# First RMS norm: new order of work on ScalarE and VectorE, and half of the first weight tile's residual split moved to GpSimd

A Trainium2 kernel in raw Bass, reviewed for correctness before it was run.

## The reference

~~~python
import jax, jax.numpy as jnp
from jax import lax
import numpy as np
import math
D_MODEL = 1024
BATCH = 1
SEQ = 256
DEPTH = 2
N_EVEN = (DEPTH + 1) // 2
N_ODD = DEPTH // 2
A_WIDTH = D_MODEL // 2
A_GROUP = 128
A_GROUPS = A_WIDTH // A_GROUP
A_CHUNK = 128
LN_EPS = 1e-5
B_WIDTH = D_MODEL // 2
B_HEAD = 64
B_HEADS = B_WIDTH // B_HEAD
LORA_W = 64
LORA_A = 64
LORA_G = 128
GN_EPS = 64e-5
SHIFT_W = 3 * B_WIDTH + LORA_W + LORA_A + LORA_G
EVEN_IN = 2 * A_WIDTH + SHIFT_W
C_HEAD = 64
C_HEADS = D_MODEL // C_HEAD
C_PATTERNS = ((128, 1), (512, 4), (2048, 16))
Q_BLOCK = 128
NEG_INF = -1e30
D_FF = 2816
CONV_WIDTH = 3
RMS_EPS = 1e-6
def rmsnorm(x, g):
    xf = x.astype(jnp.float32)
    y = xf * lax.rsqrt(jnp.mean(xf * xf, axis=-1, keepdims=True) + RMS_EPS)
    return (y * g.astype(jnp.float32)).astype(x.dtype)
def shift_prev(h):
    return jnp.pad(h, ((0, 0), (1, 0), (0, 0)))[:, :-1]
def chunked_spatial_gating(u, v, ln_g, ln_b, w_s, b_s):
    bsz, t_len, _ = v.shape
    vf = v.astype(jnp.float32)
    mean = jnp.mean(vf, axis=-1, keepdims=True)
    var = jnp.mean(jnp.square(vf - mean), axis=-1, keepdims=True)
    vn = (vf - mean) * lax.rsqrt(var + LN_EPS) * ln_g.astype(jnp.float32) + ln_b.astype(jnp.float32)
    vc = vn.reshape(bsz, t_len // A_CHUNK, A_CHUNK, A_GROUPS, A_GROUP)
    causal = jnp.tril(jnp.ones((A_CHUNK, A_CHUNK), jnp.float32))
    mixed = jnp.einsum('gts,bnsgc->bntgc', w_s.astype(jnp.float32) * causal, vc)
    mixed = mixed + b_s.astype(jnp.float32).T[None, None, :, :, None]
    return u * mixed.reshape(bsz, t_len, A_WIDTH).astype(u.dtype)
def rwkv7_time_mix(p, mu, w0, w2, a0, a2, g2, k_k, k_a, r_k, gn_g, gn_b):
    bsz, t_len, _ = p.shape
    p = p + (shift_prev(p) - p) * mu
    cuts = np.cumsum([B_WIDTH, B_WIDTH, B_WIDTH, LORA_W, LORA_A])
    r, k, v, lw, la, lg = jnp.split(p, [int(c) for c in cuts], axis=-1)
    w = -jax.nn.softplus(-(w0 + jnp.tanh(lw) @ w2)) - 0.5
    decay = jnp.exp(-jnp.exp(w.astype(jnp.float32)))
    a = jax.nn.sigmoid(a0 + la @ a2)
    g = jax.nn.sigmoid(lg) @ g2
    def heads(z):
        return z.reshape(bsz, t_len, B_HEADS, B_HEAD).astype(jnp.float32)
    kk = heads(k * k_k)
    kk = kk * lax.rsqrt(jnp.maximum(jnp.sum(kk * kk, -1, keepdims=True), 1e-24))
    k = k * (1.0 + (a - 1.0) * k_a)
    rh, kh, vh, ah, wh = heads(r), heads(k), heads(v), heads(a), decay.reshape(bsz, t_len, B_HEADS, B_HEAD)
    def step(S, inp):
        r_t, w_t, k_t, v_t, kk_t, a_t = inp
        sa = jnp.einsum('bhvk,bhk->bhv', S, -kk_t)
        S = (S * w_t[:, :, None, :] + sa[..., None] * (kk_t * a_t)[:, :, None, :]
             + v_t[..., None] * k_t[:, :, None, :])
        return S, jnp.einsum('bhvk,bhk->bhv', S, r_t)
    tm = lambda z: jnp.swapaxes(z, 0, 1)
    S0 = jnp.zeros((bsz, B_HEADS, B_HEAD, B_HEAD), jnp.float32)
    _, o = lax.scan(step, S0, (tm(rh), tm(wh), tm(kh), tm(vh), tm(kk), tm(ah)))
    o = tm(o)
    mean = jnp.mean(o, -1, keepdims=True)
    var = jnp.mean(jnp.square(o - mean), -1, keepdims=True)
    o = ((o - mean) * lax.rsqrt(var + GN_EPS) * gn_g.reshape(B_HEADS, B_HEAD).astype(jnp.float32)
         + gn_b.reshape(B_HEADS, B_HEAD).astype(jnp.float32))
    bonus = jnp.sum(rh * kh * r_k.astype(jnp.float32), -1, keepdims=True) * vh
    out = (o + bonus).reshape(bsz, t_len, B_WIDTH).astype(p.dtype)
    return out * g
def dilated_attention(q, k, v):
    bsz, t_len = q.shape[:2]
    qf = q.astype(jnp.float32) * (C_HEAD ** -0.5)
    kf = k.astype(jnp.float32)
    vf = v.astype(jnp.float32)
    def block(t0):
        qb = lax.dynamic_slice_in_dim(qf, t0, Q_BLOCK, axis=1)
        i = t0 + jnp.arange(Q_BLOCK)
        outs, lses = [], []
        for window, dil in C_PATTERNS:
            j = jnp.arange(window // dil + 1)
            pos = i[:, None] - dil * j[None, :]
            valid = pos >= 0
            idx = jnp.maximum(pos, 0)
            kg = jnp.take(kf, idx, axis=1)
            vg = jnp.take(vf, idx, axis=1)
            s = jnp.einsum('bihd,bijhd->bhij', qb, kg)
            s = jnp.where(valid[None, None], s, NEG_INF)
            lse = jax.nn.logsumexp(s, axis=-1)
            pr = jnp.exp(s - lse[..., None])
            outs.append(jnp.einsum('bhij,bijhd->bihd', pr, vg))
            lses.append(lse)
        wts = jax.nn.softmax(jnp.stack(lses), axis=0)
        wts = jnp.transpose(wts, (0, 1, 3, 2))[..., None]
        return jnp.sum(wts * jnp.stack(outs), axis=0)
    starts = jnp.arange(t_len // Q_BLOCK) * Q_BLOCK
    ob = lax.map(block, starts)
    out = jnp.swapaxes(ob, 0, 1).reshape(bsz, t_len, C_HEADS * C_HEAD)
    return out.astype(q.dtype)
def conv_glu_ffn(h, w_up, conv_w, conv_b, w_down):
    z = h @ w_up
    z1 = shift_prev(z)
    z2 = shift_prev(z1)
    z = conv_w[0] * z2 + conv_w[1] * z1 + conv_w[2] * z + conv_b
    gate, val = jnp.split(z, 2, axis=-1)
    return (jax.nn.silu(gate) * val) @ w_down
def first_inputs(seed: int = 0) -> dict:
    key = jax.random.key(seed)
    cnt = [0]
    def nk():
        cnt[0] += 1
        return jax.random.fold_in(key, cnt[0])
    def nrm(shape, scale):
        return scale * jax.random.normal(nk(), shape, jnp.float32)
    def gain(shape):
        return 1.0 + 0.02 * jax.random.normal(nk(), shape, jnp.float32)
    def unif(shape, lo, hi):
        return jax.random.uniform(nk(), shape, jnp.float32, lo, hi)
    D, E, O = D_MODEL, N_EVEN, N_ODD
    return {
        "x": nrm((BATCH, SEQ, D), 1.0),
        "ev_norm": gain((E, D)),
        "ev_w_in": nrm((E, D, EVEN_IN), D ** -0.5),
        "ev_ln_g": gain((E, A_WIDTH)),
        "ev_ln_b": nrm((E, A_WIDTH), 0.02),
        "ev_w_s": nrm((E, A_GROUPS, A_CHUNK, A_CHUNK), A_CHUNK ** -0.5),
        "ev_b_s": gain((E, A_GROUPS, A_CHUNK)),
        "ev_mu": unif((E, SHIFT_W), 0.0, 1.0),
        "ev_w0": unif((E, B_WIDTH), -6.5, -1.5),
        "ev_w2": nrm((E, LORA_W, B_WIDTH), 0.5 * LORA_W ** -0.5),
        "ev_a0": nrm((E, B_WIDTH), 0.1),
        "ev_a2": nrm((E, LORA_A, B_WIDTH), 0.5 * LORA_A ** -0.5),
        "ev_g2": nrm((E, LORA_G, B_WIDTH), LORA_G ** -0.5),
        "ev_k_k": 0.85 + nrm((E, B_WIDTH), 0.02),
        "ev_k_a": gain((E, B_WIDTH)),
        "ev_r_k": nrm((E, B_HEADS, B_HEAD), 0.1),
        "ev_gn_g": gain((E, B_WIDTH)),
        "ev_gn_b": nrm((E, B_WIDTH), 0.02),
        "ev_w_out": nrm((E, D, D), D ** -0.5),
        "od_norm": gain((O, D)),
        "od_w_qkv": nrm((O, D, 3 * D), D ** -0.5),
        "od_w_out": nrm((O, D, D), D ** -0.5),
        "ff_norm": gain((DEPTH, D)),
        "ff_w_up": nrm((DEPTH, D, 2 * D_FF), D ** -0.5),
        "ff_conv_w": nrm((DEPTH, CONV_WIDTH, 2 * D_FF), CONV_WIDTH ** -0.5),
        "ff_conv_b": nrm((DEPTH, 2 * D_FF), 0.02),
        "ff_w_down": nrm((DEPTH, D_FF, D), D_FF ** -0.5),
        "final_norm": gain((D,)),
    }
def first_block(x, ev_norm, ev_w_in, ev_ln_g, ev_ln_b, ev_w_s, ev_b_s, ev_mu, ev_w0, ev_w2,
              ev_a0, ev_a2, ev_g2, ev_k_k, ev_k_a, ev_r_k, ev_gn_g, ev_gn_b, ev_w_out,
              od_norm, od_w_qkv, od_w_out, ff_norm, ff_w_up, ff_conv_w, ff_conv_b, ff_w_down,
              final_norm):
    bsz, t_len, _ = x.shape
    for layer in range(DEPTH):
        j = layer // 2
        if layer % 2 == 0:
            h = rmsnorm(x, ev_norm[j])
            p = h @ ev_w_in[j]
            y_a = chunked_spatial_gating(p[..., :A_WIDTH], p[..., A_WIDTH:2 * A_WIDTH],
                                         ev_ln_g[j], ev_ln_b[j], ev_w_s[j], ev_b_s[j])
            y_b = rwkv7_time_mix(p[..., 2 * A_WIDTH:], ev_mu[j], ev_w0[j], ev_w2[j], ev_a0[j],
                                 ev_a2[j], ev_g2[j], ev_k_k[j], ev_k_a[j], ev_r_k[j],
                                 ev_gn_g[j], ev_gn_b[j])
            x = x + jnp.concatenate([y_a, y_b], axis=-1) @ ev_w_out[j]
        else:
            h = rmsnorm(x, od_norm[j])
            qkv = (h @ od_w_qkv[j]).reshape(bsz, t_len, 3, C_HEADS, C_HEAD)
            y = dilated_attention(qkv[:, :, 0], qkv[:, :, 1], qkv[:, :, 2])
            x = x + y @ od_w_out[j]
        x = x + conv_glu_ffn(rmsnorm(x, ff_norm[layer]), ff_w_up[layer], ff_conv_w[layer],
                             ff_conv_b[layer], ff_w_down[layer])
    return rmsnorm(x, final_norm)
N_MIXERS = 2
N_HEADS = 8
HEAD_DIM = D_MODEL // N_HEADS
ATTN_WIDTH = N_HEADS * HEAD_DIM
BLOCK = 256
TOPK_BLOCKS = 3
QUERY_CHUNK = 32
D_FF_2 = int(math.ceil((8 * D_MODEL / 3) / 256) * 256)
N_ATTN_LAYERS = (DEPTH + 1) // 2
N_CONV_LAYERS = DEPTH // 2
EPS = 1e-6
def rms_norm(x, gain):
    xf = x.astype(jnp.float32)
    y = xf * lax.rsqrt(jnp.mean(xf * xf, axis=-1, keepdims=True) + EPS)
    return (y * gain.astype(jnp.float32)).astype(x.dtype)
def modulate(x, gain, shift, scale):
    return rms_norm(x, gain) * (1 + scale[:, None, :]) + shift[:, None, :]
def moba_attention(h, w_qkv, w_o, q_gain, k_gain):
    B, S, _ = h.shape
    qkv = (h @ w_qkv).reshape(B, S, 3, N_HEADS, HEAD_DIM).transpose(2, 0, 3, 1, 4)
    q = rms_norm(qkv[0], q_gain) * (HEAD_DIM ** -0.5)
    k = rms_norm(qkv[1], k_gain)
    v = qkv[2]
    n_blocks = -(-S // BLOCK)
    pad = n_blocks * BLOCK - S
    kp = jnp.pad(k, ((0, 0), (0, 0), (0, pad), (0, 0)))
    vp = jnp.pad(v, ((0, 0), (0, 0), (0, pad), (0, 0)))
    k_blocks = kp.reshape(B, N_HEADS, n_blocks, BLOCK, HEAD_DIM)
    v_blocks = vp.reshape(B, N_HEADS, n_blocks, BLOCK, HEAD_DIM)
    k_mean = jnp.mean(k_blocks.astype(jnp.float32), axis=3).astype(k.dtype)
    n_sel = min(TOPK_BLOCKS, n_blocks)
    bi = jnp.arange(B)[:, None, None, None]
    hi = jnp.arange(N_HEADS)[None, :, None, None]
    blk_ids = jnp.arange(n_blocks)
    def chunk(ci):
        q0 = ci * QUERY_CHUNK
        nb = q0 // BLOCK
        qc = lax.dynamic_slice_in_dim(q, q0, QUERY_CHUNK, axis=2)
        k_own = lax.dynamic_slice_in_dim(kp, nb * BLOCK, BLOCK, axis=2)
        v_own = lax.dynamic_slice_in_dim(vp, nb * BLOCK, BLOCK, axis=2)
        route = jnp.einsum('bhqd,bhnd->bhqn', qc, k_mean).astype(jnp.float32)
        route = jnp.where(blk_ids < nb, route, -jnp.inf)
        _, idx = lax.top_k(route, n_sel)
        k_sel = k_blocks[bi, hi, idx]
        v_sel = v_blocks[bi, hi, idx]
        qpos = q0 + jnp.arange(QUERY_CHUNK)
        kpos = nb * BLOCK + jnp.arange(BLOCK)
        s_own = jnp.einsum('bhqd,bhkd->bhqk', qc, k_own).astype(jnp.float32)
        s_own = jnp.where(kpos[None, :] <= qpos[:, None], s_own, -jnp.inf)
        s_sel = jnp.einsum('bhqd,bhqjkd->bhqjk', qc, k_sel).astype(jnp.float32)
        slot_ok = jnp.arange(n_sel) < nb
        s_sel = jnp.where(slot_ok[:, None], s_sel, -jnp.inf)
        s_sel = s_sel.reshape(B, N_HEADS, QUERY_CHUNK, n_sel * BLOCK)
        p = jax.nn.softmax(jnp.concatenate([s_own, s_sel], axis=-1), axis=-1).astype(v.dtype)
        p_own = p[..., :BLOCK]
        p_sel = p[..., BLOCK:].reshape(B, N_HEADS, QUERY_CHUNK, n_sel, BLOCK)
        return (jnp.einsum('bhqk,bhkd->bhqd', p_own, v_own)
                + jnp.einsum('bhqjk,bhqjkd->bhqd', p_sel, v_sel))
    o = lax.map(chunk, jnp.arange(S // QUERY_CHUNK))
    o = o.transpose(1, 0, 3, 2, 4).reshape(B, S, ATTN_WIDTH)
    return o @ w_o
def short_conv(h, w_in, conv_w, w_out):
    S = h.shape[1]
    b_gate, c_gate, u = jnp.split(h @ w_in, 3, axis=-1)
    u = c_gate * u
    up = jnp.pad(u, ((0, 0), (CONV_WIDTH - 1, 0), (0, 0)))
    y = sum(conv_w[j] * up[:, j:j + S] for j in range(CONV_WIDTH))
    return (b_gate * y) @ w_out
def swiglu(h, w_gate_up, w_down):
    g, u = jnp.split(h @ w_gate_up, 2, axis=-1)
    return (jax.nn.silu(g) * u) @ w_down
def second_inputs(seed: int = 0) -> dict:
    key = jax.random.key(seed)
    ks = jax.random.split(key, 16)
    f32 = jnp.float32
    nrm = lambda k, shape, s: (jax.random.normal(k, shape, f32) * s)
    return {
        "x": nrm(ks[0], (BATCH, SEQ, D_MODEL), 1.0),
        "c": nrm(ks[1], (BATCH, D_MODEL), 1.0),
        "w_ada": nrm(ks[2], (DEPTH, D_MODEL, 6 * D_MODEL), 0.5 * D_MODEL ** -0.5),
        "b_ada": nrm(ks[3], (DEPTH, 6 * D_MODEL), 0.02),
        "norm_mix": 1.0 + nrm(ks[4], (DEPTH, D_MODEL), 0.02),
        "norm_ffn": 1.0 + nrm(ks[5], (DEPTH, D_MODEL), 0.02),
        "w_qkv": nrm(ks[6], (N_ATTN_LAYERS, D_MODEL, 3 * ATTN_WIDTH), D_MODEL ** -0.5),
        "w_o": nrm(ks[7], (N_ATTN_LAYERS, ATTN_WIDTH, D_MODEL), ATTN_WIDTH ** -0.5),
        "q_gain": 1.0 + nrm(ks[8], (N_ATTN_LAYERS, HEAD_DIM), 0.02),
        "k_gain": 1.0 + nrm(ks[9], (N_ATTN_LAYERS, HEAD_DIM), 0.02),
        "w_in": nrm(ks[10], (N_CONV_LAYERS, D_MODEL, 3 * D_MODEL), D_MODEL ** -0.5),
        "conv_w": nrm(ks[11], (N_CONV_LAYERS, CONV_WIDTH, D_MODEL), CONV_WIDTH ** -0.5),
        "w_out": nrm(ks[12], (N_CONV_LAYERS, D_MODEL, D_MODEL), D_MODEL ** -0.5),
        "w_gate_up": nrm(ks[13], (DEPTH, D_MODEL, 2 * D_FF_2), D_MODEL ** -0.5),
        "w_down": nrm(ks[14], (DEPTH, D_FF_2, D_MODEL), D_FF_2 ** -0.5),
    }
def second_block(x, c, w_ada, b_ada, norm_mix, norm_ffn, w_qkv, w_o, q_gain, k_gain,
              w_in, conv_w, w_out, w_gate_up, w_down):
    sc = jax.nn.silu(c)
    for i in range(DEPTH):
        mod = sc @ w_ada[i] + b_ada[i]
        sh_m, sc_m, g_m, sh_f, sc_f, g_f = jnp.split(mod, 6, axis=-1)
        h = modulate(x, norm_mix[i], sh_m, sc_m)
        j = i // N_MIXERS
        if i % N_MIXERS == 0:
            y = moba_attention(h, w_qkv[j], w_o[j], q_gain[j], k_gain[j])
        else:
            y = short_conv(h, w_in[j], conv_w[j], w_out[j])
        x = x + g_m[:, None, :] * y
        h = modulate(x, norm_ffn[i], sh_f, sc_f)
        x = x + g_f[:, None, :] * swiglu(h, w_gate_up[i], w_down[i])
    return x
def setup_inputs(seed=0):
    out = dict(first_inputs(seed))
    for name, value in second_inputs(seed + 1).items():
        if name != "x":
            out[name + "_2"] = value
    return out
def reference(
    x, ev_norm, ev_w_in, ev_ln_g, ev_ln_b, ev_w_s, ev_b_s, ev_mu, ev_w0, ev_w2, ev_a0, ev_a2,
    ev_g2, ev_k_k, ev_k_a, ev_r_k, ev_gn_g, ev_gn_b, ev_w_out, od_norm, od_w_qkv, od_w_out,
    ff_norm, ff_w_up, ff_conv_w, ff_conv_b, ff_w_down, final_norm, c_2, w_ada_2, b_ada_2,
    norm_mix_2, norm_ffn_2, w_qkv_2, w_o_2, q_gain_2, k_gain_2, w_in_2, conv_w_2, w_out_2,
    w_gate_up_2, w_down_2,
):
    x = first_block(
        x, ev_norm, ev_w_in, ev_ln_g, ev_ln_b, ev_w_s, ev_b_s, ev_mu, ev_w0, ev_w2, ev_a0,
        ev_a2, ev_g2, ev_k_k, ev_k_a, ev_r_k, ev_gn_g, ev_gn_b, ev_w_out, od_norm, od_w_qkv,
        od_w_out, ff_norm, ff_w_up, ff_conv_w, ff_conv_b, ff_w_down, final_norm,
    )
    return second_block(
        x, c_2, w_ada_2, b_ada_2, norm_mix_2, norm_ffn_2, w_qkv_2, w_o_2, q_gain_2, k_gain_2,
        w_in_2, conv_w_2, w_out_2, w_gate_up_2, w_down_2,
    )
_drawn_inputs = setup_inputs
def setup_inputs(seed=0):
    import zlib
    import numpy as np
    out = dict(_drawn_inputs(seed))
    spreads = {}
    factors = {'ev_ln_g': 6.084,
     'ev_ln_b': 5.54,
     'ev_b_s': 4.177,
     'ev_w2': 7.608,
     'ev_a0': 3.474,
     'ev_k_k': 8.0,
     'ev_k_a': 7.139,
     'ev_gn_g': 7.647,
     'ev_gn_b': 6.885,
     'od_norm': 8.0,
     'ff_norm': 3.044,
     'ff_conv_b': 3.024,
     'norm_mix_2': 4.675,
     'norm_ffn_2': 6.736,
     'q_gain_2': 8.0,
     'k_gain_2': 8.0}
    for name, (base, spread) in spreads.items():
        noise = np.random.default_rng([zlib.crc32(name.encode()), seed]).standard_normal(out[name].shape)
        drawn = base * np.exp(spread * noise) if base else spread * noise
        out[name] = __import__('jax').numpy.asarray(drawn.astype(out[name].dtype))
    for name, factor in factors.items():
        out[name] = (out[name] * factor).astype(out[name].dtype)
    return out
~~~

## The kernel before

This version passed the check below.

Parts that the change does not touch are left out, as marked.

~~~python
from contextlib import ExitStack
import numpy as np
import concourse.bass as bass
from concourse import mybir
F32 = mybir.dt.float32
U32 = mybir.dt.uint32
F32R = mybir.dt.float32r
ALU = mybir.AluOpType
ACT = mybir.ActivationFunctionType
AX = mybir.AxisListType.X
D = 1024
T = 256
FF = 2816
NK = 8
NF = FF // 128
NS = 2
SLOT = 4096
NB = 4
HALF = 2048
KAPPA = float(np.exp(-0.5))
NEG = -1e30
FIRST = [("up0", 0), ("qkv", 0), ("up1", 0), ("qkv2", 2), ("up2", 0), ("cin", 1, 0), ("up3", 0)]
C_ID, C_ONE, C_BLK, C_HM = 0, 128, 256, 384
C_BOD = 392
C_BMO = C_BOD + 384
C_UI = C_BMO + 384
C_US = C_UI + 128
C_CEN = C_US + 128
# ... lines 29 to 32 left out
NC = C_Y64 + 6 * 64
# ... lines 34 to 78 left out
TWO = [(n, q) for n in range(2) for q in range(2)]
CIN_PART = (1, 2, 0)
REST = [("AK", 0), ("AK", 1), ("RB", 0), ("RB", 1), ("RK", 0), ("RK", 1)]
ADA_AT = [
# ... lines 83 to 89 left out
MOD_Q = {0: 0, 1: 1, 3: 2, 4: 3}
OD = [("s", 0), ("p", 0), ("keys", 7), ("s", 1), ("p", 1), ("v", 0), ("wh", 0),
# ... lines 92 to 99 left out
MO = [("wh", 0), ("one", 0), ("wl", 0), ("ks", 0), ("kn", 0), ("on", 0), ("wh", 1), ("wl", 1),
# ... lines 101 to 115 left out
LATER = {4: [8, 9], 6: [18, 19, 20, 21]}
HELD = sum(LATER.values(), [])
AT_ONCE = [n for n in range(24) if n not in HELD]
# ... lines 119 to 150 left out
ADA = ada_order()
# ... lines 152 to 158 left out
SUM_AT = sum_order()
# ... lines 160 to 237 left out
def bank_plan():
    P = Banks()
# ... lines 240 to 368 left out
def program(nc, A, consts, out):
    with ExitStack() as ctx:
        def sb(name, cols, dt=F32, rows=128):
            return ctx.enter_context(nc.sbuf_tensor(name, [rows, cols], dt))
        def part(scope, name, cols, dt=F32):
            return scope.enter_context(nc.sbuf_tensor(name, [128, cols], dt))
# ... lines 375 to 389 left out
        WHI = [sb(f"whi{i}", HALF, F32R)[:, :] for i in range(NB)]
        WLO = [sb(f"wlo{i}", HALF, F32R)[:, :] for i in range(NB)]
        X = c3(sb("x", 2 * D)[:, :], 2)
        XN = c3(sb("xn", 2 * D)[:, :], 2)
        YT = [c3(sb(f"y{i}", NK * T, F32R)[:, :], NK) for i in ("hi", "lo")]
        CT = sb("consts_sb", NC)
        COL = sb("cols", 6 * 128 + 8)
        MODC = sb("modc", 2 * 4 * 8)
        SM = sb("small", 192)
        ONE_R32 = sb("one_r", 128, F32R)[:, :]
        NORM = ExitStack()
        TMPS = [part(NORM, f"tmp{i}", 512)[:, :] for i in range(2)]
        NORM.close()
        AHI, ALO = (sb(f"ada{i}", 512, F32R)[:, :] for i in ("hi", "lo"))
        MIX, PRE, SOLVE = ExitStack(), ExitStack(), ExitStack()
        RW = part(MIX, "mix", 32 * 256)
        HT0 = [c3(part(PRE, f"h{i}", NK * T, F32R)[:, :], NK) for i in ("hi", "lo")]
        PR = part(PRE, "pre", 25 * 256)
        PRE.close()
        SV = part(SOLVE, "solve", 45 * 256)
# ... lines 410 to 412 left out
        AR = part(ctx, "arena", 36 * 256)
        GBT = part(ctx, "gates", 16 * 256)
        ACC = [part(ctx, f"acc{i}", 512) for i in range(2)]
        ATT = part(ctx, "att", 96)
        ROWT = part(ctx, "rows", 512)
        MG = part(ctx, "mgain", 32)[:, :].rearrange("p (l q k) -> p l q k", l=2, q=2)
        PS = [ctx.enter_context(nc.psum_tensor(f"ps{i}", [128, 512], F32)) for i in range(8)]
# ... lines 420 to 429 left out
        S = Sems(lambda name: ctx.enter_context(nc.semaphore(name)))
# ... lines 431 to 479 left out
        AHEAD = NB - 1
# ... lines 481 to 501 left out
        def first_piece(x, p):
            return x[:, 1024 * p:1024 * p + 1024]
        def first_hi(e, p):
            e.wait_ge(S["ring0"], landed[0])
            e.activation(first_piece(WHI[0], p), first_piece(ring[0], p), ACT.Copy).then_inc(S[("w_hi0", "w_hi")[p]], 1)
        def first_lo(e, p):
            e.wait_ge(S[("w_hi0", "w_hi")[p]], 1)
            e.tensor_tensor(first_piece(WLO[0], p), first_piece(ring[0], p), first_piece(WHI[0], p).bitcast(F32),
# ... lines 510 to 528 left out
        PRS = [PR[:, 4224 + 128 * t:4352 + 128 * t] for t in range(7)]
# ... lines 530 to 559 left out
        OMU = sm(14)
        st6, mv = sm(12), sm(8)
        SC, RQ = sm(8), sm(16)
        KR = sm(16).rearrange("p (j n h) -> p j n h", j=2, n=2)
        XF = XN.rearrange("p n c -> p (n c)")
        LNG, LNB, WS, BS = XF[:, 0:512], XF[:, 512:1024], XF[:, 1024:1536], XF[0:1, 1536:2048]
        W2A, G2 = PR[:, 5312:5824], PR[:, 5824:6336]
        Rm, Km, Vm, Am, KKm = (c3(rw(4 * i, 1024), 4) for i in range(5))
        VT = rw(20, 1024).rearrange("p (n c) -> p n c", n=2)
        GATE, P1, P2 = c3(rw(24, 1024), 4), c3(rw(28, 1024), 4), Vm
        W0 = c3(PR[:, 0:1024], 4)
        EP = PR[:, 0:1032].rearrange("p (j n t) -> p j n t", j=4, n=2)
        TMP = c3(PR[:, 1088:2112], 4)
        SS = PR[:, 2112:3144].rearrange("p (j n t) -> p j n t", j=4, n=2)
        LOR = c3(PR[:, 3200:3712], 2)
        EMS = [x.rearrange("p (j n t) -> p j n t", j=2, n=2) for x in TMPS]
        EM = [EMS[j // 2][:, j % 2] for j in range(4)]
        VN = [PR[:, 3200 + 512 * n:3712 + 512 * n] for n in range(2)]
        MX = c3(XF[:, 0:1024], 4)
        MIXED = [("lora", LOR, 12, 0), ("k", Km, 4, 0), ("k", Km, 4, 1), ("r", Rm, 0, 0), ("r", Rm, 0, 1),
# ... lines 580 to 595 left out
        SA = [PR[:, 2112 + 512 * n:2624 + 512 * n] for n in range(2)]
        S0 = c3(sv(41, 256), 4)
        BTok, KTok = TMPS
        OSQ = [c3(PR[:, 512 * n:512 * n + 512], 4) for n in range(2)]
        OP = [c3(PR[:, 5312 + 512 * n:5824 + 512 * n], 4) for n in range(2)]
        ORS = [c3(PR[:, 1088 + 512 * n:1600 + 512 * n], 4) for n in range(2)]
        REST_OF = {"AK": (AKm, Kt, At, C_US), "RB": (RBm, Bt, Rt, C_UI), "RK": (RKm, Kt, Rt, C_UI)}
# ... lines 603 to 609 left out
        GB = [[GBT[:, 1024 * (2 * l + f):1024 * (2 * l + f) + 1024] for f in range(2)] for l in range(2)]
        modc = MODC[:, :].rearrange("p (l q k) -> p l q k", l=2, q=4)
        AW = c3(area(16, 4096), NK)
        FN = area(24, 1024)
        FX = [area(4 * n, 1024) for n in range(2)]
        QT, KT = c3(area(0, 2048), NK), c3(area(8, 2048), NK)
        VV = area(16, 2048).rearrange("p (n c) -> p n c", n=2)
        smx = [AR[:, 6144 + 384 * i:6528 + 384 * i] for i in range(4)]
        pts = [AR[:, 7680 + 384 * i:8064 + 384 * i] for i in range(4)]
        CG, CV = c3(area(0, 1024), 4), c3(area(4, 1024), 4)
        pairs = [c3(x, 2) for x in (AR[:, 6144:6912], AR[:, 6912:7680], XN[:, 0, 0:768], XN[:, 1, 0:768])]
        KEYS = slice(0, 128), slice(128, 384)
        def stats(heads):
            return [ATT[:, 2 * heads * i:2 * heads * (i + 1)].rearrange("p (h n) -> p h n", n=2) for i in range(3)]
        GAIN = [cc("ev_norm", 0, 8), cc("ff_norm", 0, 8), cc("od_norm", 0, 8), cc("ff_norm", 8, 8),
                MG[:, 0, 0, :], MG[:, 0, 1, :], MG[:, 1, 0, :], MG[:, 1, 1, :]]
        SHIFT = [None] * 4 + [modc[:, l, 2 * q, :] for l, q in TWO]
        SUM_OF = [None, "ev_out", "down0", "od_out", "down1", "o2", "down2", "out2", "down3"]
        GATE_OF = [None] * 5 + [GB[l][f] for l, f in TWO]
# ... lines 629 to 639 left out
        COL_ORDER = (6, 0, 1, 2, 3, 4, 5)
# ... lines 641 to 708 left out
        def squares_no(k, n):
            return 2 * norm_no(k, n) - 4 * (k > 4)
        def act_squares(e, k, n, halves=(0, 1)):
            ss = norm_t[:, 8 * n:8 * n + 2]
            for h in halves:
                c = slice(512 * h, 512 * h + 512)
                e.wait_ge(*x_ready(k, n, h))
                e.activation(XN[:, n, c], X[:, n, c], ACT.Square, scale=D ** -0.5,
                             accum_out=ss[:, h:h + 1]).then_inc(S["x_squared"], 1)
        def act_two_squares(e, n, h):
            c, ss = slice(512 * h, 512 * h + 512), two_t[:, 8 * n:8 * n + 4]
            e.wait_ge(*x_ready(4, n, h))
            e.activation(XN[:, n, c], X[:, n, c], ACT.Square, scale=1e-3, accum_out=ss[:, h:h + 1])
            e.wait_ge(S["fx"], 2 * n + h + 1)
            e.activation(zraw[2 * n + h], FX[n][:, c], ACT.Square, accum_out=ss[:, 2 + h:3 + h]).then_inc(S["two_squared"], 1)
        def act_two_root(e, n):
            v = two_t[:, 8 * n + 4:8 * n + 5]
            e.wait_ge(S["x_mean"], norm_no(4, n))
            e.activation(v, v, ACT.Sqrt, scale=1.0 / D, bias=EPS2).then_inc(S["x_root"], 1)
        def dve_factored(e, n, h):
            c = slice(512 * h, 512 * h + 512)
            e.wait_ge(*x_ready(4, n, h))
            e.wait_ge(S["fn_in"], 16)
            e.tensor_tensor(FX[n][:, c], X[:, n, c], FN[:, c], ALU.mult).then_inc(S["fx"], 1)
        def dve_two_rstd(e, n):
            v, r = (two_t[:, 8 * n + 4 + i:8 * n + 5 + i] for i in range(2))
            e.wait_ge(S["two_squared"], 2 * n + 2)
            e.tensor_reduce(v, two_t[:, 8 * n:8 * n + 4], AX, ALU.add).then_inc(S["x_mean"], 1)
            e.wait_ge(S["x_root"], norm_no(4, n))
            e.reciprocal(r, v).then_inc(S["x_rstd"], 1)
            return r
        def dve_one_mean(e):
            sums = two_t[:, :].rearrange("p (n c) -> p n c", n=2)
            e.wait_ge(S["two_squared"], 4)
            e.tensor_tensor(ONE_R[:, 0:2], sums[:, :, 0], sums[:, :, 1], ALU.add).then_inc(S["one_mean"], 1)
        def act_one_root(e):
            e.wait_ge(S["one_mean"], 1)
            e.activation(ONE_R[:, 0:2], ONE_R[:, 0:2], ACT.Sqrt, scale=1e6 / D, bias=EPS).then_inc(S["one_root"], 1)
        def dve_one_normed(e):
            e.wait_ge(S["one_root"], 1)
            e.reciprocal(ONE_R[:, 2:4], ONE_R[:, 0:2]).then_inc(S["one_rstd"], 1)
            e.wait_ge(S["one_rstd"], 1)
            for n in range(2):
                e.wait_ge(S["two_squared"], 2 * n + 2)
                e.tensor_scalar(X[:, n, :], FX[n], ONE_R[:, 2 + n:3 + n], None, ALU.mult).then_inc(S["x_normed"], 1)
        def act_root(e, k, n):
            first, second, root = (norm_t[:, 8 * n + i:8 * n + i + 1] for i in (3, 1, 5))
            e.wait_ge(S["x_mean"], norm_no(k, n))
            e.wait_ge(S["x_squared"], squares_no(k, n))
            e.activation(root, second, ACT.Sqrt, bias=first).then_inc(S["x_root"], 1)
        def dve_mean(e, k, n):
            ss, v = norm_t[:, 8 * n:8 * n + 1], norm_t[:, 8 * n + 3:8 * n + 4]
            e.wait_ge(S["x_squared"], squares_no(k, n) - 1)
            e.tensor_scalar(v, ss, 1e-6, None, ALU.add).then_inc(S["x_mean"], 1)
        def dve_rstd(e, k, n, mean=True):
            v, r = (norm_t[:, 8 * n + i:8 * n + i + 1] for i in (5, 4))
            if mean:
                dve_mean(e, k, n)
            e.wait_ge(S["x_root"], norm_no(k, n))
            e.reciprocal(r, v).then_inc(S["x_rstd"], 1)
            return r
        def act_shifted(e, k, n, columns):
            g, s, v = GAIN[k], SHIFT[k], c3(TMPS[1], 4)
            ps = ps_of(("tr", k, n, 1))
            e.wait_ge(S["x_turned"], 4 * k + 2 * n + 2)
            e.wait_ge(S["h_lo"], 4 * k + 2 * n)
            for i in columns:
                x = e.activation(v[:, i, :], ps[:, 128 * i:128 * i + 128], ACT.Identity,
                                 scale=g[:, 4 + i:5 + i], bias=s[:, 4 + i:5 + i])
                if i == 3:
                    x.then_inc(bank_sem(("tr", k, n, 1)), 1)
        def act_parted(e, k, n, ht_free, blocks=(0, 1)):
            for q in blocks:
                if SHIFT[k] is not None:
                    act_shifted(e, k, n, (2 * q, 2 * q + 1))
                e.wait_ge(*read_out(("tr", k, n, q)))
                if ht_free:
                    e.wait_ge(*ht_free)
                e.activation(ht(k)[0][:, 4 * q:4 * q + 4, 128 * n:128 * n + 128], c3(TMPS[q], 4),
                             ACT.Copy).then_inc(S["h_hi"], 1)
        def dve_parted(e, k, n, blocks=(0, 1)):
            for q in blocks:
                hi, lo = (h[:, 4 * q:4 * q + 4, 128 * n:128 * n + 128] for h in ht(k))
                e.wait_ge(S["h_hi"], 4 * k + 2 * n + q + 1)
                e.tensor_tensor(lo, c3(TMPS[q], 4), hi.bitcast(F32), ALU.subtract).then_inc(S["h_lo"], 1)
        def dve_turned(e, k, n, blocks=(0, 1)):
            for q in blocks:
                if q and SHIFT[k] is not None:
                    continue
                v, key = c3(TMPS[q], 4), ("tr", k, n, q)
                e.wait_ge(S["x_turned"], 4 * k + 2 * n + q + 1)
                if k or n:
                    e.wait_ge(S["h_lo"], 4 * k + 2 * n - 1 + q)
                if SHIFT[k] is not None:
                    for i in range(4):
                        x = e.tensor_scalar(v[:, i, :], ps_of(key)[:, 128 * i:128 * i + 128], GAIN[k][:, i:i + 1],
                                            SHIFT[k][:, i:i + 1], ALU.mult, ALU.add)
                    x.then_inc(bank_sem(key), 1)
                else:
                    e.tensor_tensor(v, c3(ps_of(key)[:, :], 4), bc(GAIN[k][:, 4 * q:4 * q + 4], 128),
                                    ALU.mult).then_inc(bank_sem(key), 1)
        def act_scaled(e, k, n, r):
            e.wait_ge(S["x_rstd"], norm_no(k, n))
            x = FX[n] if k == 4 else X[:, n, :]
            e.activation(XN[:, n, 512:1024], x[:, 512:1024], ACT.Copy, scale=r).then_inc(S["x_scaled1"], 1)
        def dve_scaled(e, k, n, r):
            e.wait_ge(S["x_rstd"], norm_no(k, n))
            x = FX[n] if k == 4 else X[:, n, :]
            e.tensor_scalar(XN[:, n, 0:512], x[:, 0:512], r, None, ALU.mult).then_inc(S["x_scaled0"], 1)
        def act_first_norm(e):
            r = [norm_t[:, 8 * n + 4:8 * n + 5] for n in range(2)]
            act_squares(e, 0, 0)
            act_root(e, 0, 0)
            act_scaled(e, 0, 0, r[0])
            act_squares(e, 0, 1)
            first_hi(e, 0)
            act_root(e, 0, 1)
            act_parted(e, 0, 0, None, [0])
            act_scaled(e, 0, 1, r[1])
            act_parted(e, 0, 0, None, [1])
            first_hi(e, 1)
            act_parted(e, 0, 1, None)
        def dve_first_norm(e):
            dve_scaled(e, 0, 0, dve_rstd(e, 0, 0))
            dve_turned(e, 0, 0, [0])
            dve_mean(e, 0, 1)
            dve_turned(e, 0, 0, [1])
            dve_scaled(e, 0, 1, dve_rstd(e, 0, 1, False))
            dve_parted(e, 0, 0, [0])
            first_lo(e, 0)
            dve_parted(e, 0, 0, [1])
            dve_turned(e, 0, 1)
            dve_parted(e, 0, 1)
            first_lo(e, 1)
        def act_norm(e, k, ht_free):
            r = [norm_t[:, 8 * n + 4:8 * n + 5] for n in range(2)]
            act_squares(e, k, 0)
            act_root(e, k, 0)
            act_scaled(e, k, 0, r[0])
            act_parted(e, k, 0, ht_free)
            act_squares(e, k, 1)
            act_root(e, k, 1)
            act_scaled(e, k, 1, r[1])
            act_parted(e, k, 1, ht_free)
        def flat_k(w, k):
            return w[:, 256 * k:256 * k + 256]
        def pe_tile(e, w, key, k_norm, fresh, pair=False, turned=()):
            hi, lo = (WHI[0], WLO[0]) if fresh else taken(e, w)
            ps = opened(e, key)
            h = ht(k_norm)
            for a in range(2):
                o = ps[:, 256 * a:256 * a + 256]
                for k in range(NK):
                    if fresh and a == 0 and k % 4 == 0:
                        e.wait_ge(S["h_lo"], 3 + k // 4)
                        if k == 0:
                            e.wait_ge(S["w_lo0"], 1)
                        else:
                            taken(e, w)
                    c = (8 * a + k) * 128 if pair else 256 * k + 128 * a
                    wh, wl = hi[:, c:c + 128], lo[:, c:c + 128]
                    e.matmul(o, wh, h[0][:, k, :], start=k == 0, stop=False)
                    e.matmul(o, wh, h[1][:, k, :], start=False, stop=False)
                    x = e.matmul(o, wl, h[0][:, k, :], start=False, stop=k == NK - 1)
                if a == 0 and turned:
                    pe_turn_back(e, k_norm, turned)
            x.then_inc(S["w_used"], 1)
        def pe_rows(e, w, key, k_norm, q):
            hi, lo = taken(e, w)
            h = ht(k_norm)
            for n in range(2):
                ps = opened(e, key(n)) if q == 0 else ps_of(key(n))
                o, t = ps[:, 256 * q:256 * q + 256], slice(128 * n, 128 * n + 128)
                for k in range(NK):
                    e.matmul(o, h[0][:, k, t], flat_k(hi, k), start=k == 0, stop=False)
                    e.matmul(o, h[0][:, k, t], flat_k(lo, k), start=False, stop=False)
                    x = e.matmul(o, h[1][:, k, t], flat_k(hi, k), start=False, stop=k == NK - 1)
            x.then_inc(S["w_used"], 1)
        def pe_sum_part(e, name, n, hi, lo, k, src_k, total, halves=(0, 1)):
            t = slice(128 * n, 128 * n + 128)
            w = [c3(x, 2) for x in (hi, lo)]
            for i in range(2):
                for l, r in ((0, 0), (0, 1), (1, 0)):
                    for h in halves:
                        first, last = k + i == 0 and (l, r) == (0, 0), k + i == total - 1 and l == 1
                        ps = opened(e, ("sum", name, n, h)) if first else ps_of(("sum", name, n, h))
                        x = e.matmul(ps[:, :], YT[l][:, src_k + i, t], w[r][:, i, 512 * h:512 * h + 512],
                                     start=first, stop=last)
            return x
        SUM_NO = {name: i for i, name in enumerate(SUM_OF[1:])}
        def pe_sum_rows(e, w, name, k, src_k, total, kept, ready, before=None):
            e_w = taken(e, w)
            for m in ready or ():
                e.wait_ge(*m)
            if k + 2 <= total - 4:
                pe_sum_part(e, name, 0, *e_w, k, src_k, total)
                pe_sum_part(e, name, 1, *e_w, k, src_k, total).then_inc(S["w_used"], 1)
                return
            kept.append((*e_w, k, src_k))
            if ready is None:
                return
            if len(kept) == 1:
                pe_sum_part(e, name, 0, *e_w, k, src_k, total)
                return
            k_norm = SUM_OF.index(name)
            for h in range(2):
                pe_sum_part(e, name, 0, *e_w, k, src_k, total, [h]).then_inc(S["sum_part"], 1)
            if before:
                e.wait_ge(*before())
            pe_sum_part(e, name, 1, *kept[0], total, [0])
            pe_sum_part(e, name, 1, *kept[1], total, [0]).then_inc(S["sum_part"], 1)
            if k_norm < 4:
                pe_turn(e, k_norm, 0)
            pe_sum_part(e, name, 1, *kept[0], total, [1]).then_inc(S["w_used"], 1)
            if 4 <= k_norm < 8:
                pe_turn(e, k_norm, 0)
            pe_sum_part(e, name, 1, *kept[1], total, [1]).then_inc(S["w_used"], 1)
        def sum_done(k, n, h):
            name = SUM_OF[k]
            if (n, h) != (1, 1):
                return S["sum_part"], 3 * SUM_NO[name] + 2 * n + h + 1
            if name.startswith("down"):
                return used_up((name, 20), 0)
            return used_up((name, 4), 1)
        def dve_residual(e, k, n, halves=(0, 1)):
            name, gate = SUM_OF[k], GATE_OF[k] if k < len(GATE_OF) else None
            for h in halves:
                c, key = slice(512 * h, 512 * h + 512), ("sum", name, n, h)
                x = X[:, n, c]
                e.wait_ge(*sum_done(k, n, h))
                if gate is None:
                    e.tensor_tensor(x, x, ps_of(key)[:, :], ALU.add).then_inc(bank_sem(key), 1)
                else:
                    dve_gated(e, k, n, h)
                    added(e, k, n, h)
        def dve_gated(e, k, n, h):
            c, key = slice(512 * h, 512 * h + 512), ("sum", SUM_OF[k], n, h)
            l, f = divmod(k - 5, 2)
            e.wait_ge(*sum_done(k, n, h))
            e.wait_ge(*read_out(("ada", 12 * l + 6 * f + 4 + h)))
            e.tensor_tensor(XN[:, n, c], ps_of(key)[:, :], GATE_OF[k][:, c], ALU.mult).then_inc(bank_sem(key), 1)
        def added(e, k, n, h):
            c = slice(512 * h, 512 * h + 512)
            e.wait_ge(*read_out(("sum", SUM_OF[k], n, h)))
            e.tensor_tensor(X[:, n, c], X[:, n, c], XN[:, n, c], ALU.add).then_inc(S["x_gated"], 1)
        def dve_norm_after_sum(e, k):
            dve_residual(e, k, 0)
            dve_scaled(e, k, 0, dve_rstd(e, k, 0))
            if k > 4:
                dve_gated(e, k, 1, 0)
                dve_turned(e, k, 0)
                dve_gated(e, k, 1, 1)
                dve_parted(e, k, 0, [0])
                e.wait_ge(*x_ready(k, 1, 0))
                added(e, k, 1, 1)
                dve_parted(e, k, 0, [1])
            else:
                dve_residual(e, k, 1, [0])
                dve_turned(e, k, 0)
                dve_parted(e, k, 0)
                dve_residual(e, k, 1, [1])
            dve_scaled(e, k, 1, dve_rstd(e, k, 1))
            dve_turned(e, k, 1)
            dve_parted(e, k, 1)
        def act_load_root(e):
            e.wait_ge(S["eps"], 1)
            e.activation(ROOT, EPS, ACT.Sqrt)
        def sync_program(e):
            w = Stream()
            for n in range(2):
                e.dma_start(X[:, n, :], A["x"][0, 128 * n:128 * n + 128, :]).then_inc(S[f"x{n}"], 16)
            load(e, 0)
            load_rows(e, 0)
            load(e, 1)
            for t in range(1, 6):
                load_rows(e, t)
            for dst, src in ((W2A[0:64, :], A["ev_w2"][0]), (W2A[64:128, :], A["ev_a2"][0]), (G2, A["ev_g2"][0])):
                e.dma_start(dst, src).then_inc(S["lora_in"], 16)
            e.dma_start(CT[:, C_ONE:], consts[:, C_ONE:]).then_inc(S["consts_in"], 16)
            w.made = 1
            refill(e, [0])
            refill(e, w.go())
            refill(e, w.go())
            refill(e, w.go())
            e.wait_ge(S["x_turned"], 4)
            for dst, src in ((LNG, wide(A["ev_ln_g"])), (LNB, wide(A["ev_ln_b"])),
                             (c3(WS, 4), A["ev_w_s"][0].rearrange("g t s -> t g s")), (BS, flat(A["ev_b_s"]))):
                e.dma_start(dst, src).then_inc(S["ln_in"], 16)
            for _ in range(8 + 2 + 1):
                refill(e, w.go())
            refill(e, w.go(0))
            sent = [0]
            def ada_load(done, end):
                while sent[0] < min(end, done + 2):
                    n, z = divmod(sent[0], 2)
                    sent[0] += 1
                    l, p, h = ada_block(n)
                    src = A["w_ada_2"][l].rearrange("(k p) n -> p k n", p=128)
                    if n:
                        e.wait_ge(S["ada_acc"], 8 * (n - 1) + 4 * z + 4)
                    e.dma_start(AW[:, 4 * z:4 * z + 4, :],
                                src[:, 4 * z:4 * z + 4, p * D + 512 * h:p * D + 512 * h + 512]).then_inc(S[f"ada_in{z}"], 16)
            def tiles(stage, k, count):
                first, end = ADA[stage]["range"]
                e.wait_ge(S["h_lo"], 4 * k + 4)
                ada_load(first, end)
                for m in range(count):
                    refill(e, w.go())
                    i = ADA[stage]["step", ("tile", m)]
                    if i is not None:
                        ada_load(i + 1, end)
            def ffn(f, k):
                first, end = ADA[f"ffn{f}"]["range"]
                e.wait_ge(S["h_lo"], 4 * k + 4)
                ada_load(first, end)
                for what, i in walk(f):
                    if what == "tile" or what == "rows":
                        refill(e, w.go(0 if (what, i) == ("rows", 20) else AHEAD))
                    elif what == "step" and i is not None:
                        ada_load(i + 1, end)
            def residual():
                for i in range(4):
                    refill(e, w.go(AHEAD * (i < 3)))
            ffn(0, 1)
            tiles("qkv", 2, 8)
            for _ in range(4):
                refill(e, w.go())
            residual()
            ffn(1, 3)
            for _ in range(12):
                refill(e, w.go())
            residual()
            ffn(2, 5)
            tiles("cin", 6, 12)
            residual()
            ffn(3, 7)
            o_dram = out[0].rearrange("(n p) d -> p n d", p=128)
            for n in range(2):
                for h in range(2):
                    c = slice(512 * h, 512 * h + 512)
                    e.wait_ge(*x_ready(8, n, h))
                    e.dma_start(o_dram[:, n, c], X[:, n, c]).then_inc(S["out"], 16)
            e.wait_ge(S["out"], 64)
        def gpsimd_program(e):
            def eye(x, sem):
                e.tensor_copy(x, rep(CT[:, C_E64:C_E64 + 64], 8)).then_inc(sem, 1)
            def flat64(x):
                return x.rearrange("p g j c -> p (g j) c")
            e.wait_ge(S["consts_in"], 16)
            for n in range(2):
                eye(flat64(Tc[n]), S["t_eye"])
            e.wait_ge(S["g_mm"], 2)
            for n in range(2):
                eye(flat64(Yb[0][n]), S["y_eye"])
            e.wait_ge(S["col_turned"], 7)
            for n in range(2):
                eye(flat64(TTc[n]), S["tt_eye"])
            e.wait_ge(S["tilted"], 6)
            for n in range(2):
                e.memset(flat64(LTc[n]), 0.0).then_inc(S["tt_eye"], 1)
            e.wait_ge(S["rk_mm"], 2)
            for n in range(2):
                eye(flat64(Yb[1][n]), S["y_eye"])
            e.wait_ge(*used_up("v", 1))
            for x in AKm:
                e.memset(x[:, :, :, :], 0.0).then_inc(S["rest_zero"], 1)
            e.wait_ge(S["ya_mm"], 2)
            for x in RBm:
                e.memset(x[:, :, :, :], 0.0).then_inc(S["rest_zero"], 1)
            for x in TTm:
                e.memset(x[:, :, :, 0:64], 0.0).then_inc(S["tt_zero"], 1)
            for i in (1, 2, 3):
                for n in range(2):
                    e.wait_ge(S["t_mm"], 2 * (i - 1) + n + 1)
                    eye(flat64(Yb[(i - 1) % 2][n]), S["y_eye"])
            e.wait_ge(S["p2"], 1)
            e.memset(RKm[0][:, :, :, :], 0.0).then_inc(S["rest_zero"], 1)
            e.wait_ge(S["rest_mm"], 4)
            e.memset(RKm[1][:, :, :, :], 0.0).then_inc(S["rest_zero"], 1)
            for k, gate in enumerate(GATE_OF[:8]):
                if gate is not None:
                    added(e, k, 1, 0)
        def scalar_program(e):
            w = Stream()
            e.dma_start(CT[:, C_ID:C_ID + 128], consts[:, C_ID:C_ID + 128]).then_inc(S["ident_in"], 16)
            load_rows(e, 6)
            act_load_root(e)
            act_first_norm(e)
            w.made = 1
            def mixed(m):
                name, o, mu0, q = MIXED[m]
                e.wait_ge(*used_up(name, q))
                ps = ps_of((name, q))
                for a in range(2):
                    x = e.activation(o[:, 2 * q + a, :], ps[:, 256 * a:256 * a + 256], ACT.Copy,
                                     scale=OMU[:, mu0 + 2 * q + a:mu0 + 2 * q + a + 1])
                x.then_inc(S["mix_own"], 1)
            def is_mixed(m):
                return read_out((MIXED[m][0], MIXED[m][3]))
            split_hi(e, w.go(2))
            e.wait_ge(S["omu"], 1)
            mixed(0)
            e.wait_ge(*is_mixed(0))
            e.activation(LOR[0:64, 0, :], LOR[0:64, 0, :], ACT.Tanh).then_inc(S["lora_tanh"], 1)
            e.activation(LOR[:, 1, :], LOR[:, 1, :], ACT.Sigmoid).then_inc(S["lora_sig"], 1)
            split_hi(e, w.go(2))
            mixed(1)
            split_hi(e, w.go())
            mixed(2)
            for which, q in TWO:
                key = ("sg", which, q)
                e.wait_ge(S["lora_mm"], q + 1)
                for a in range(2):
                    j = 2 * q + a
                    x = e.activation((W0 if which == 0 else Am)[:, j, :], ps_of(key)[:, 256 * a:256 * a + 256],
                                     ACT.Sigmoid, bias=cc("ev_w0" if which == 0 else "ev_a0", j))
                x.then_inc(bank_sem(key), 1)
            e.preload_act_table_set("natural_log_exp_and_others")
            for q in range(2):
                e.wait_ge(*is_mixed(1 + q))
                for j in (2 * q, 2 * q + 1):
                    x = e.activation(TMP[:, j, :], Km[:, j, :], ACT.Square, scale=cc("ev_k_k", j))
                x.then_inc(S["kk_squared"], 1)
            split_hi(e, w.go())
            def exps(js):
                e.wait_ge(S["ss_mid"], 2)
                e.wait_ge(S["h_lo"], 4)
                for j in js:
                    for n in range(2):
                        i = 2 * j + n
                        e.activation(EP[:, j, n, :], SS[:, j, n, :], ACT.Exp, scale=-KAPPA, bias=KS[:, i:i + 1])
                        x = e.activation(EM[j][:, n, :], SS[:, j, n, 1:129], ACT.Exp, scale=KAPPA, bias=NKS[:, i:i + 1])
                x.then_inc(S["exps"], 1)
            exps((0, 1))
            exps((2, 3))
            for q in range(2):
                t = TMP[:, 2 * q:2 * q + 2, :]
                e.wait_ge(*read_out(("nm", q)))
                e.activation(t, t, ACT.Ln).then_inc(S["kk_log"], 1)
                e.wait_ge(S["kk_log"], q + 1)
                e.activation(t, t, ACT.Exp, scale=-0.5).then_inc(S["kk_rstd"], 1)
            split_hi(e, w.go())
            for q in range(2):
                e.wait_ge(S["g_mm"], q + 1)
                for a in range(2):
                    j = 2 * q + a
                    ps = ps_of(("g", q))[:, 256 * a:256 * a + 256]
                    e.activation(P1[:, j, :], ps, ACT.Copy, scale=cc("ev_gn_g", j))
                e.activation(GATE[:, 2 * q:2 * q + 2, :], c3(ps_of(("g", q))[:, :], 2),
                             ACT.Copy).then_inc(bank_sem(("g", q)), 1)
            e.wait_ge(S["e2"], 1)
            e.activation(E1, E2, ACT.Exp, scale=KAPPA).then_inc(S["s0_scale"], 1)
            for n in range(2):
                q = mv[:, 4 * n:4 * n + 4]
                e.wait_ge(S["va_mean"], n + 1)
                e.activation(q[:, 2:3], q[:, 1:2], ACT.Ln, bias=LN_EPS).then_inc(S["va_log"], 1)
                e.wait_ge(S["va_log"], n + 1)
                e.activation(q[:, 3:4], q[:, 2:3], ACT.Exp, scale=-0.5).then_inc(S["va_rstd"], 1)
            split_hi(e, w.go())
            mixed(3)
            split_hi(e, w.go())
            mixed(4)
            split_hi(e, w.go())
            for q in range(2):
# ... lines 1173 to 1521 left out
        def vector_program(e):
# ... lines 1523 to 1782 left out
            for h in range(2):
                dve_residual(e, 4, 0, [h])
                dve_factored(e, 0, h)
            dve_scaled(e, 4, 0, dve_two_rstd(e, 0))
            dve_residual(e, 4, 1, [0])
            dve_turned(e, 4, 0)
            dve_factored(e, 1, 0)
            dve_parted(e, 4, 0, [0])
            dve_residual(e, 4, 1, [1])
            dve_parted(e, 4, 0, [1])
            dve_factored(e, 1, 1)
            dve_scaled(e, 4, 1, dve_two_rstd(e, 1))
            dve_turned(e, 4, 1)
            dve_parted(e, 4, 1)
            dve_one_mean(e)
# ... lines 1798 to 2384 left out
_INS = ['x', 'ev_norm', 'ev_w_in', 'ev_ln_g', 'ev_ln_b', 'ev_w_s', 'ev_b_s', 'ev_mu', 'ev_w0', 'ev_w2', 'ev_a0',
# ... lines 2386 to 2389 left out
def kernel(**inputs):
# ... lines 2391 to 2396 left out
    for name in _INS:
        a = _np.ascontiguousarray(inputs[name])
        arrays[f"in_{name}_dram"] = a
        args[name] = nc.dram_tensor(f"in_{name}_dram", a.shape, _mybir.dt.from_np(a.dtype), kind="ExternalInput").ap()
    table = const_table()
    arrays["consts_dram"] = table
    consts = nc.dram_tensor("consts_dram", table.shape, _mybir.dt.float32, kind="ExternalInput").ap()
    out = nc.dram_tensor("out_0_dram", (1, T, D), _mybir.dt.float32, kind="ExternalOutput").ap()
# ... lines 2405 to 2408 left out
~~~

## The change

The change shortens the start of the kernel, where the first norm and the splitting of the first weight tile into high and low float32r parts compete for ScalarE and VectorE. Row block 1 is scaled earlier, so that TensorE can transpose it while block 0 is still being parted, and the two blocks' turn and part steps are interleaved. The low half of the first weight piece is computed on GpSimd, which is idle at that point. `first_hi(e, 0)` moves behind the scaling of block 1.

~~~diff
--- before.py
+++ after.py
@@ -820,25 +820,25 @@
             act_squares(e, 0, 0)
             act_root(e, 0, 0)
             act_scaled(e, 0, 0, r[0])
             act_squares(e, 0, 1)
-            first_hi(e, 0)
             act_root(e, 0, 1)
             act_parted(e, 0, 0, None, [0])
             act_scaled(e, 0, 1, r[1])
+            first_hi(e, 0)
             act_parted(e, 0, 0, None, [1])
             first_hi(e, 1)
             act_parted(e, 0, 1, None)
         def dve_first_norm(e):
             dve_scaled(e, 0, 0, dve_rstd(e, 0, 0))
             dve_turned(e, 0, 0, [0])
             dve_mean(e, 0, 1)
+            dve_scaled(e, 0, 1, dve_rstd(e, 0, 1, False))
             dve_turned(e, 0, 0, [1])
-            dve_scaled(e, 0, 1, dve_rstd(e, 0, 1, False))
             dve_parted(e, 0, 0, [0])
-            first_lo(e, 0)
+            dve_turned(e, 0, 1, [0])
             dve_parted(e, 0, 0, [1])
-            dve_turned(e, 0, 1)
+            dve_turned(e, 0, 1, [1])
             dve_parted(e, 0, 1)
             first_lo(e, 1)
         def act_norm(e, k, ht_free):
             r = [norm_t[:, 8 * n + 4:8 * n + 5] for n in range(2)]
@@ -1053,8 +1053,9 @@
             def eye(x, sem):
                 e.tensor_copy(x, rep(CT[:, C_E64:C_E64 + 64], 8)).then_inc(sem, 1)
             def flat64(x):
                 return x.rearrange("p g j c -> p (g j) c")
+            first_lo(e, 0)
             e.wait_ge(S["consts_in"], 16)
             for n in range(2):
                 eye(flat64(Tc[n]), S["t_eye"])
             e.wait_ge(S["g_mm"], 2)
~~~

## The check

The check is the build for the chip, then a run in the instruction-level simulator with its race detector on. The run must end, and the outputs must be finite and agree with the reference within bounds. The ways it can end:

A. it passes
B. a data race: two accesses to the same memory (SBUF, PSUM or DRAM) that nothing orders, a PSUM bank conflict among them
C. a semaphore race: a wait that different increments can meet, or an increment or clear that is not ordered with a wait and can change what the wait sees
D. deadlock or hang: instructions wait on each other for ever, whether the build finds the cycle, the simulator stops, or the run times out
E. NaN or inf turns up in an output or on the way
F. wrong values: finite, but they differ from the reference by more than the check allows
G. a read of memory that was never written or still holds another tile's data, or an access out of bounds
H. the build refuses the kernel: no space, an operand or instruction that the hardware rules do not allow, or a check of the builder such as low-precision accumulation
I. the chip stops the program with an error

## The review, before the run

**VectorE order.**
- `dve_mean(e, 0, 1)` needs `x_squared` >= 3. `dve_rstd(e, 0, 1, False)` needs `x_root` >= 2.
- ScalarE now reaches `act_root(e, 0, 1)` straight after its four squares, and that step needs only `x_mean` >= 2 and `x_squared` >= 4.
- Neither side waits for `dve_turned(e, 0, 0, [1])`, so there is no cycle.
- `dve_scaled` overwrites `XN[:, 1, 0:512]`, which `act_squares` used as scratch. `x_root` = 2 comes after `x_squared` = 4, so this is safe.

**TMPS reuse.**
- `dve_turned(e, 0, 1, [0])` waits for `h_lo` >= 1, which `dve_parted(e, 0, 0, [0])` has just given.
- That part step waited for `h_hi` >= 1, so ScalarE has also finished reading `TMPS[0]`.
- Block 1 needs `h_lo` >= 2 after `dve_parted(e, 0, 0, [1])`. It is safe for the same reason.
- The `h_lo` increments keep the order (0,0), (0,1), (1,0), (1,1), so TensorE's `3 + k // 4` keeps its meaning.

**ScalarE order.** `first_hi(e, 0)` now delays `h_hi` = 2 until ring 0 has landed. That load is issued early on SyncE and needs nothing from this chain.

**PSUM.** The four `tr` banks are read by VectorE in the same key order as before. `read_out` counts and `x_turned` 1 to 4 still match.

**`first_lo(e, 0)` on GpSimd.**
- It touches only SBUF: it reads `ring[0]` and `WHI[0]` columns 0:1024 and writes the same columns of `WLO[0]`.
- Its inputs are ordered by `w_hi0` >= 1.
- TensorE waits for `w_lo0` >= 1 before its first matmul, so the read of `WLO[0]` is ordered.
- Later writes to `WHI[0]` and `WLO[0]` must follow TensorE's use of tile 0, and so also follow GpSimd.
- GpSimd already runs an fp32 `tensor_tensor` in `added`. A float32r output there is new but not obviously refused.

**The ring slot deserves the least trust.** After `first_lo(e, 0)`, `ring[0]` has two readers of its low half, on different engines:
- GpSimd reads columns 0:1024 and signals `w_lo0`.
- VectorE reads columns 1024:2048 in `first_lo(e, 1)` and evidently signals `w_lo`.

SyncE runs `w.made = 1` and then `refill(e, [0])`, which with `NS = 2` puts the next tile into `ring[0]`. The body of `refill` is not shown and the change does not touch it. Its natural guard is the ordinary split counter, `w_lo` >= 1.

Before the change that was enough. VectorE did both pieces in order, so the second piece's increment covered the first. The kernel relies on this elsewhere, for example where only the last of four `tensor_scalar` instructions carries `then_inc`.

Now VectorE's `first_lo(e, 1)` follows only ScalarE's `w_hi`. Nothing VectorE waits for descends from GpSimd. Of the code shown, only TensorE waits for `w_lo0`, and SyncE does not wait for TensorE's use of tile 0 before this refill. So the DMA write into `ring[0][:, 0:1024]` and GpSimd's read of it have no edge between them.

In time GpSimd probably finishes first. It starts when `first_hi(e, 0)` ends, while VectorE still has several part steps to do. The values would then be right, but a detector that goes by ordering would still object. The skill's GPSIMD Engine Reference puts a two-input op there at about 2.6 cycles per element, so the 1024-column read lasts over 2 µs and the window is real.

The change is safe only if `refill` already waits for `w_lo0`, or for TensorE's use of the tile. With both pieces on VectorE there was no reason to write either wait.

**Numerics.** It is the same subtraction in fp32, and no other arithmetic changes.

Chances: A 0.22, B 0.67, C 0.02, D 0.02, E 0.01, F 0.02, G 0.01, H 0.03, I 0.00.

Forecast: B

## The result

The version failed with a data race.

~~~text
RaceCondition: Single-core race (core 0)
WRITE(ring0) without proper synchronization with prior op READ(ring0) which is Pool instruction #6, but this WRITE is only synchronized with Pool instructions through #4. The current op is SDMA packets on HWDGE queue of SP (qSPDynamicHW) engines 0,1,2,3,4,5,6,7,8,9,10,11,12,13,14,15 (#29 on engine 0).
Prior Instruction I-438 :  PL TensorTensor wait:S[s_w_hi0]>=1 out=[dt.float32r@wlo0_set:[[2048, 128], [1, 1024]]] in=[dt.float32@ring0_set:[[4096, 128], [1, 1024]], dt.float32@whi0_set:[[2048, 128], [1, 1024]]] op=AluOpType.subtract  update:S[s_w_lo0]++1
Current Instruction I-82 :  SP DMACopy wait:S[s_w_lo]>=1 out=[dt.float32@ring0_set:[[4096, 128], [512, 8], [1, 512]]] in=[dt.float32@in_ev_w_in_dram_set+512:[[2816, 128], [360448, 8], [1, 512]]] queue=qSPDynamicHW mode=Copy oob_is_err=True cce_op=AluOpType.bypass single_packet=False ant_dge_precooked=True  update:S[s_ring0]+=16
~~~

## The repair

A later version passed the same check. Against the failing version:

~~~diff
--- before.py
+++ after.py
@@ -980,18 +980,19 @@
             load(e, 0)
             load_rows(e, 0)
             load(e, 1)
             for t in range(1, 6):
                 load_rows(e, t)
             for dst, src in ((W2A[0:64, :], A["ev_w2"][0]), (W2A[64:128, :], A["ev_a2"][0]), (G2, A["ev_g2"][0])):
                 e.dma_start(dst, src).then_inc(S["lora_in"], 16)
             e.dma_start(CT[:, C_ONE:], consts[:, C_ONE:]).then_inc(S["consts_in"], 16)
             w.made = 1
+            e.wait_ge(S["w_lo0"], 1)
             refill(e, [0])
             refill(e, w.go())
             refill(e, w.go())
             refill(e, w.go())
             e.wait_ge(S["x_turned"], 4)
             for dst, src in ((LNG, wide(A["ev_ln_g"])), (LNB, wide(A["ev_ln_b"])),
                              (c3(WS, 4), A["ev_w_s"][0].rearrange("g t s -> t g s")), (BS, flat(A["ev_b_s"]))):
                 e.dma_start(dst, src).then_inc(S["ln_in"], 16)
             for _ in range(8 + 2 + 1):
~~~

## Why

**The fault.** The change moves `first_lo(e, 0)` from VectorE to the head of GpSimd's program. That instruction reads columns 0:1024 of `ring[0]` and of `WHI[0]`, and writes the same columns of `WLO[0]`. The second piece, `first_lo(e, 1)`, stays at the end of `dve_first_norm`. So `ring[0]`, the landing buffer of the first weight tile, now has low-part readers on two engines.

SyncE reuses that buffer early. After `w.made = 1` it runs `refill(e, [0])`. The message shows what this becomes: instruction I-82, a DMA on SP's queue that writes `ring0` in the pattern `[[4096, 128], [512, 8], [1, 512]]`. That is 8 × 512 = 4096 columns, the whole slot. Its wait is `S[s_w_lo]>=1`.

The GpSimd read is I-438: a subtraction over `[[4096, 128], [1, 1024]]` of `ring0` which waits for `S[s_w_hi0]>=1` and updates `s_w_lo0`. It never touches `s_w_lo`. The DMA overwrites the columns that it reads.

**Why the old guard no longer covers it.** Before the change VectorE ran both pieces, the first ahead of the second. The increment of `w_lo`, which by the names and the message belongs to the second piece, therefore stood for both. That version passed the check.

After the change, one chain leads to `w_lo`: ScalarE's `first_hi(e, 1)`, then VectorE's second piece. The other leads from `first_hi(e, 0)` to GpSimd's first piece and `w_lo0`. They share an ancestor on ScalarE, but no edge runs from the GpSimd instruction to `w_lo`.

In the code shown the only wait for `w_lo0` is TensorE's, in `pe_tile`, and SyncE waits for nothing of TensorE's before this refill. This agrees with the tool: the read is Pool instruction #6, and the write is synchronized with Pool only through #4.

**The repair.** One line is added on SyncE, ahead of `refill(e, [0])`:

`e.wait_ge(S["w_lo0"], 1)`

I-438 increments `w_lo0` on completion, so the DMA is now issued only after GpSimd's read has ended. The existing wait for `w_lo` goes on covering VectorE's piece. This is a real ordering edge between the two accesses, so it cures the fault and does not merely silence the detector.

It closes no cycle. `w_lo0` depends on GpSimd and on ScalarE's `first_hi(e, 0)`, which need `ring[0]` to have landed, and SyncE has issued that load with `load(e, 0)` further up. The first norm's chain also needs `x`, which SyncE issues first, and the identity and gain loads, none of which stand behind the new wait on SyncE.

**What had no part in it.** The repair leaves the reordering in `act_first_norm` and `dve_first_norm` as it was, and keeps `first_lo(e, 0)` on GpSimd. The repaired version passes, so neither the new order nor the float32r output on GpSimd is at fault.

**Not settled.** The body of `refill` is left out; its wait is known here from the message alone. No run shows whether the DMA ever overtook the read in time, nor what values would have come out. What edge orders the DMA after Pool #4 is not shown either.

## On a chip

By the message, nothing in the failing version makes the DMA wait for this GpSimd read, so a late GpSimd would read a later tile's weights from `ring0`, subtract the old high part and leave finite but wrong low parts in `WLO[0]`. Whether it would be late on a chip is not run: the code puts `dve_parted(e, 0, 1)` and the second piece ahead of `w_lo`, which gives GpSimd a lead, but the Trainium skill's SBUF page says that VectorE instructions with two SBUF inputs contend with GpSimd instructions that read SBUF, and this can use up part of that lead. This rests on the code and that page.

## The review in hindsight

The forecast was right in letter and in place. The step that decided it was to ask who else reads the buffer once the work is split: "`ring[0]` has two readers of its low half, on different engines". It then followed the reuse on SyncE and found that "Nothing VectorE waits for descends from GpSimd". The guard inside `refill` was inferred as `w_lo` >= 1, and the message confirms it as the wait of the DMA.

The review also said that GpSimd's consumer side was safe because TensorE waits for `w_lo0`, and kept this apart from the reuse of the source, which that wait does not protect.

One weak spot: "In time GpSimd probably finishes first" was argued from the order of work alone. It left out the SBUF port that GpSimd shares with VectorE, whose `dve_parted` steps have two SBUF inputs. The forecast did not rest on it.

## What to carry to other kernels

When one of two instructions that share a completion signal moves to another engine, list every wait that used the later instruction's increment to stand for both. The consumer of the result may have its own wait, as TensorE had here, while the DMA that refills the source buffer has none. Check that each read of the buffer, on every engine, has an edge, direct or through other instructions, to the buffer's next writer: here one wait for the moved instruction's existing semaphore supplied the missing edge, and the check passed. A likely lead in time is no such edge.
